# A change to a kernel

A Trainium2 kernel in raw Bass. Each change is traced through the code before it is run; then its result is given, and at the end why.

## The inputs

From the reference program:

~~~python
D_MODEL = 1024
BATCH = 1
SEQ = 256
DEPTH = 2
HEAD_DIM = 64
HEADS_PER_GROUP = 8
DILATION_GROUPS = ((128, 1), (512, 4), (2048, 16))
N_GROUPS = len(DILATION_GROUPS)
N_ATTN_HEADS = N_GROUPS * HEADS_PER_GROUP
QKV_WIDTH = N_ATTN_HEADS * HEAD_DIM
ATTN_OUT = HEADS_PER_GROUP * HEAD_DIM
CONV_WIDTH = D_MODEL
CONV_K = 3
D_FF = ((8 * D_MODEL // 3) + 127) // 128 * 128
IN_WIDTH = 3 * QKV_WIDTH + 3 * CONV_WIDTH + 2 * D_MODEL
NUM_BUCKETS = 32
MAX_DISTANCE = 2048
BLOCK = 128
N_SUB = 3
EPS = 1e-6
NEG_INF = -1e30
DEPTH_2 = 1
CHUNK = 64
N_HEADS = 16
N_KV_HEADS = 4
WINDOW = 128
WINDOW_CHUNKS = WINDOW // CHUNK
N_BUCKETS = 32
MAX_DISTANCE_2 = 128
LRU_WIDTH = D_MODEL
LRU_BLOCKS = 16
LRU_BLOCK = LRU_WIDTH // LRU_BLOCKS
CONV_WIDTH_2 = 4
LRU_C = 8.0
D_FF_2 = 2816
RMS_EPS = 1e-6
Q_W = N_HEADS * HEAD_DIM
KV_W = N_KV_HEADS * HEAD_DIM
IN_W = Q_W + 2 * KV_W + 2 * LRU_WIDTH
N_BRANCHES = 2
NEG_INF_2 = -1e30
_drawn_inputs = setup_inputs
def setup_inputs(seed=0):
    out = dict(first_inputs(seed))
    for name, value in second_inputs(seed + 1).items():
        if name != "x":
            out[name + "_2"] = value
    return out
def setup_inputs(seed=0):
    import zlib
    import numpy as np
    out = dict(_drawn_inputs(seed))
    spreads = {}
    factors = {'rg_a_b_2': 4.374, 'attn_sinks_2': 8.0, 'ffn2_post_g_2': 3.552}
    for name, (base, spread) in spreads.items():
        noise = np.random.default_rng([zlib.crc32(name.encode()), seed]).standard_normal(out[name].shape)
        drawn = base * np.exp(spread * noise) if base else spread * noise
        out[name] = __import__('jax').numpy.asarray(drawn.astype(out[name].dtype))
    for name, factor in factors.items():
        out[name] = (out[name] * factor).astype(out[name].dtype)
    return out
~~~

## The kernel

This version passes the check below. Parts that the changes do not touch are left out, as marked.

~~~python
import itertools
import math
from contextlib import ExitStack
import concourse.bass as bass
from concourse import mybir
F32 = mybir.dt.float32
F32R = mybir.dt.float32r
ALU = mybir.AluOpType
ACT = mybir.ActivationFunctionType
AX = mybir.AxisListType.X
P = 128
T = 256
D = 1024
KC = D // P
FF = 2816
UC = 256
NG = FF // UC
DEPTH = 2
HD = 64
QKV = 1536
EPS = 1e-6
NEG = -1e30
ADA_UNITS = 3 * D // UC
STAGES = ("ffn", "mix1", "ffn", "ffn", "mix1", "ffn", "ffn", "mix2", "ffn")
UNITS = {"ffn": 3 * NG, "mix1": 48, "mix2": 34}
BASE = [sum(UNITS[k] for k in STAGES[:s]) for s in range(len(STAGES))]
# ... lines 27 to 33 stand in the diff
CONV_AT = (2, 8, 14, 20)
TAIL_AT1, TAIL_AT2 = 30, 14
V_ADA = 0
V_NORM = 72
V_C = 120
V_CONV = 200
V_FINAL = 248
V_G2 = 256
V_CONV2 = 304
V_CONVB2 = 336
V_BA = 344
V_BX = 352
V_LAM = 360
V_BG = 368
def up_unit(i, kh):
    return kh if i == 0 else 3 * i - 1 + kh
def down_unit(i):
    return 3 * i + 4 if i < NG - 1 else 3 * NG - 1
LATE = down_unit(NG - 3)
HALVED = (0, 1, BASE[6] + 1)
def finished(n):
    s = max(q for q in range(len(STAGES)) if BASE[q] <= n)
    k = n - BASE[s]
    if STAGES[s] != "ffn" or s == 6 or not LATE <= k <= LATE + 2:
        return n + 1
    return BASE[s] + (LATE + 3 if k == LATE else k)
def is_up(s, k):
    return STAGES[s] == "ffn" and k not in [down_unit(i) for i in range(NG)]
def slot_tables():
    slot, prev, full, last, free = [], [], [], {}, {}
    raws = [16, 16, 16]
    for s, kind in enumerate(STAGES):
        for k in range(UNITS[kind]):
            n = len(slot)
            if kind == "ffn" and k % 4 == 3 or kind != "ffn" and k == UNITS[kind] - 2:
                c = 3
            else:
                c = min(range(3), key=lambda q: free.get(q, -1))
            slot.append(c)
            prev.append(last.get(c, -1))
            last[c] = n
            free[c] = n + 3.5 if kind == "ffn" and k == LATE and s != 6 else n
            raws[n % 3] += 32 if is_up(s, k) else 16
            full.append(raws[n % 3])
    return slot, prev, full
SLOT, PREV, RAW_FULL = slot_tables()
BLOCKS = (((1, 0), (0, 0), (2, 0), (0, 1)), ((0, 0), (1, 1), (0, 1), (2, 1)))
def width(s):
    return (1 + s % 2) * P
def chunk_of(hu):
    return hu // 3 - 1 if hu % 3 == 2 and hu >= 5 else None
def ada_no(p, u):
    return u - 8 if p == 0 else 4 + (p - 1) * ADA_UNITS + u
def ffn_ada(s):
    phases = {0: (0, 8, 1, 8), 2: (3, 0, 3, 10), 3: (3, 10, 4, 8)}
    if s not in phases:
        return [None] * NG, [None] * NG
    p0, u0, p1, u1 = phases[s]
    units = [(p0, u) for u in range(u0, 12 if p1 > p0 else u1)] + [(p1, u) for u in range(u1 if p1 > p0 else 0)]
    units = iter(units)
    mid, end = [None] * NG, [None] * NG
    for i in range(1, NG):
        mid[i] = next(units) if s or i > 1 else None
        end[i] = next(units) if s == 0 and i in (5, 7, 9) else None
    return mid, end
TWICE = [ada_no(*u) for u in ffn_ada(0)[1] if u]
def ada_full(n):
    return n + 2 - sum(k < n for k in TWICE)
MIX_ADA = (1, 3, 5, 6, 8, 10, 12, 14, 16)
TAIL_ADA = (0, 1, 3, 5, 7, 9, 11)
def mix_ada(s):
    return [(s, u) for u in range(8, 12)] + [(s + 1, u) for u in range(6)]
BARE = (5, 7)
def stat_events():
    ev = [("n", 0, t) for t in range(2)]
    for s in range(NORMS):
        first = "f" if s == 5 else "p"
        if s in BARE or s == 8:
            ev += [(first, s, t) for t in range(2)]
            ev += [("n", s + 1, t) for t in range(2)] if s < 8 else []
# ... lines 114 to 137 left out
def build(nc, a, out):
    ctx = ExitStack()
    with ctx:
        def sb(name, shape, dt=F32, where=None):
            return (where or ctx).enter_context(nc.sbuf_tensor(name, shape, dt))
        def sem(name):
            return ctx.enter_context(nc.semaphore(name))
        scr1 = nc.dram_tensor("bias_lines_1", (COPIES, 41 * 256), F32, kind="Internal").ap()
# ... lines 146 to 195 left out
        with ExitStack() as r:
# ... lines 197 to 200 left out
            lines = sb("lines", [16, 6, 384], F32, r)
# ... lines 202 to 209 left out
            mL1 = sb("mL1", [P, KC, T], F32R, r)
            ya1 = sb("ya1", [P, 1024], F32, r)
            m321 = sb("m321", [P, 512], F32, r)
        with ExitStack() as r:
            oH2 = sb("oH2", [P, KC, T], F32R, r)
            oL2 = sb("oL2", [P, KC, T], F32R, r)
            with ExitStack() as rr:
                q2 = sb("q2", [P, KC, T], F32, rr)
                k2 = sb("k2", [P, 2, T], F32, rr)
                k2s = sb("k2s", [P, 2, T], F32, rr)
                v2 = sb("v2", [P, 2, T], F32, rr)
            with ExitStack() as rr:
                mH2 = sb("mH2", [P, KC, T], F32R, rr)
                mL2 = sb("mL2", [P, KC, T], F32R, rr)
                ya2 = sb("ya2", [P, 512], F32, rr)
                m322 = sb("m322", [P, 512], F32, rr)
        with ExitStack() as r:
            xn_a = sb("xn_a", [P, D], F32, r)
            ub_a = sb("ub_a", [P, KC, P], F32, r)
            ada_b = sb("ada_second", [P, 2 * D], F32, r)
            final_b = sb("final_b", [P, D], F32, r)
            ub_first = sb("ub_first", [P, KC, P], F32, r)
            xn_b = sb("xn_b", [P, D], F32, r)
            ub_b = sb("ub_b", [P, KC, P], F32, r)
        ada_b = ada_b[:, :].rearrange("p (k f) -> p k f", k=KC)
        xc, gl, ra, ig, lt, lw = (acc[:, i * 512:(i + 1) * 512] for i in range(6))
        S2 = S[:, :, 0:2 * 257]
        B2 = B[:, :, 0:2 * 257].rearrange("p r (g n) -> p r g n", g=2)
        def gate_home2(kind, j):
            return f2 if kind == "gc" else f3 if j % 2 else f1
        def weights_t(s, b0, b1):
            return pT[:, s % 2 * 768 + b0 * P:s % 2 * 768 + b1 * P]
        def weights_block(s, b):
            return weights_t(s, b, b + 1)
        def logits2(s):
            w = width(s) + 1
            return S2[:, s % 2, 0:2 * w].rearrange("p (g n) -> p g n", g=2)
        wrg = raw[:, 3, :].rearrange("p (g c f) -> p g c f", g=2, c=KC)
        def norm_tiles(A):
            return (xn_a, ub_a) if A in (1, 4, 7, 8) else (xn_b, ub_b)
        def gains(A):
            if A < 6:
                return nsc[:, :], modt[:, 0:8]
            g = V_G2 + 16 * (A - 6)
            return vec[:, g:g + 8], None
        def raw_of(n):
            return raw[:, n % 3, :]
        def parts_of(n):
            c = SLOT[n]
            return (hi[:, c, :], lo[:, c, :]) if c < 3 else (w3[:, 0, :], w3[:, 1, :])
        hs = f3[:, :].rearrange("p (t f) -> p t f", t=2)
        sg = f1[:, :].rearrange("p (t f) -> p t f", t=2)
        PA = ctx.enter_context(nc.psum_tensor("PA", [P, 1024], F32))
        PB = ctx.enter_context(nc.psum_tensor("PB", [P, 1024], F32))
        PC = ctx.enter_context(nc.psum_tensor("PC", [P, 2048], F32))
        prod = [PA[:, 0:512], PA[:, 512:1024], PC[:, 1536:2048]]
        both = [PA[:, :], PC[:, 0:1024], PC[:, 1024:2048]]
        MOD = PB[:, 256:272]
        ADA_ROWS = [PB[:, 0:P], PB[:, 512:512 + P]]
        cs_wide = f1[:, 0:KC * 32].rearrange("p (k m) -> p k m", k=KC)
        MOD_ROWS = PB[:, 512:1024]
        MOD_COLS = PB[:, 0:512]
        SC = PC[:, 0:1024]
        PT = PB[:, 0:768]
        PT1 = PB[:, :].rearrange("p (e b q) -> p b e q", e=2, b=8)
        OB = PC[:, 1024:1280]
        RA = PB[:, 512:1024]
        RX = PC[:, 1536:2048]
        def first_ada(n):
            home = raw[:, n, :] if n < 4 else early[:, (1, 2, 4, 5)[n - 4], :]
            return home.rearrange("p (k f) -> p k f", k=KC)
        gate_hi = oH1[:, :, :].rearrange("p c t -> p (c t)")
        gate_lo = oL1[:, :, :].rearrange("p c t -> p (c t)")
        def pair(i):
            return PB if i % 2 else PA
        def turned(i):
            return pair(i)[:, :].rearrange("p (t x) -> p t x", t=2)[:, :, 0:UC].rearrange("p t (f q) -> p t f q", f=2)
        def by_tile(h):
            return h.rearrange("p f (t q) -> p t f q", t=2)
        raw_full = [sem(f"raw_full{i}") for i in range(4)]
# ... lines 290 to 295 stand in the diff
        hi_done, lo_done, unit_done = sem("hi_done"), sem("lo_done"), sem("unit_done")
        gu0_done, d_done = sem("gu0_done"), sem("d_done")
        sil_done, h32_done, hT_done = sem("sil_done"), sem("h32_done"), sem("hT_done")
        hH_done, hL_done = sem("hH_done"), sem("hL_done")
        x_in, x_done, sq_done, std_done = sem("x_in"), sem("x_done"), sem("sq_done"), sem("std_done")
        xn_done, tn_done, ua_done, ud_done = sem("xn_done"), sem("tn_done"), sem("ua_done"), sem("ud_done")
        nh_done, nl_done = sem("nh_done"), sem("nl_done")
        rs_done = sem("rs_done")
        gc_done = sem("gc_done")
        mod_done, mods_rdy = sem("mod_done"), sem("mods_rdy")
        mod_rowed, mod_copied = sem("mod_rowed"), sem("mod_copied")
        gate_h, gate_l = sem("gate_h"), sem("gate_l")
        gb_full, gate_mm, gate_rdy, fin_full = sem("gb_full"), sem("gate_mm"), sem("gate_rdy"), sem("fin_full")
        v_done, qa_done, qk_done = sem("v_done"), sem("qa_done"), sem("qk_done")
        b_full = [sem(f"b_full{i}") for i in range(2)]
        line_full = [sem(f"line_full{i}") for i in range(3)]
        sc_done, sc_free = sem("sc_done"), sem("sc_free")
        lg_done, ex_done, t_done = sem("lg_done"), sem("ex_done"), sem("t_done")
        nm_done, pt_done, av_done = sem("nm_done"), sem("pt_done"), sem("av_done")
        oh_done, ol_done = sem("oh_done"), sem("ol_done")
        cv_act, c32_done, cH_done = sem("cv_act"), sem("c32_done"), sem("cH_done")
        sg_done, m32_done = sem("sg_done"), sem("m32_done")
        mH_done, mL_done = sem("mH_done"), sem("mL_done")
        c_full, c_turned = sem("c_full"), sem("c_turned")
        in_full, rel_full, ones_rdy = sem("in_full"), sem("rel_full"), sem("ones_rdy")
        const_done, rowsT, vec_done, cs_done = sem("const_done"), sem("rowsT"), sem("vec_done"), sem("cs_done")
        lines_mm, lines_sb, lines_out = sem("lines_mm"), sem("lines_sb"), sem("lines_out")
        v2_done, v2_out, v2_in = sem("v2_done"), sem("v2_out"), sem("v2_in")
        rows_out, rows_in = sem("rows_out"), sem("rows_in")
        xc_done, rg_mm, gl_done = sem("xc_done"), sem("rg_mm"), sem("gl_done")
        lru_a, lru_v = sem("lru_a"), sem("lru_v")
        wrg_zero, wrg_full, sink_full = sem("wrg_zero"), sem("wrg_full"), sem("sink_full")
        b_rdy, kq_done, ks_done, cp_done = sem("b_rdy"), sem("kq_done"), sem("ks_done"), sem("cp_done")
        lam_a, lam_v = sem("lam_a"), sem("lam_v")
        out_full = sem("out_full")
        ada_v = a["ada_w"].rearrange("l (k p) f -> l p k f", p=P)
        wg_v = a["ffn_w_gate"].rearrange("l j (k p) f -> (l j) p k f", p=P)
        wu_v = a["ffn_w_up"].rearrange("l j (k p) f -> (l j) p k f", p=P)
        wd_v = a["ffn_w_down"].rearrange("l j (i f p) d -> (l j) i p f d", p=P, f=2)
        win_v = a["w_in"].rearrange("l (k p) f -> l p k f", p=P)
        wco_v = a["w_conv_out"].rearrange("l (k p) f -> l p k f", p=P)
        wao_v = a["w_attn_out"].rearrange("l (k p) f -> l p k f", p=P)
        wo_v = a["w_o"].rearrange("l (k p) f -> l p k f", p=P)
        ffn2_v = [tuple([a[f"ffn{n}_w1_2"].rearrange("l (k p) f -> l p k f", p=P),
                         a[f"ffn{n}_w3_2"].rearrange("l (k p) f -> l p k f", p=P),
                         a[f"ffn{n}_w2_2"].rearrange("l (i f p) d -> l i p f d", p=P, f=2)])
                  for n in (1, 2)]
        win2_v = a["w_in_2"].rearrange("l (k p) f -> l p k f", p=P)
        wgate2_v = a["w_gate_2"].rearrange("l (k p) f -> l p k f", p=P)
        wlru_v = a["w_lru_out_2"].rearrange("l (k p) f -> l p k f", p=P)
        wao2_v = a["w_attn_out_2"].rearrange("l (k p) f -> l p k f", p=P)
        wo2_v = a["w_o_2"].rearrange("l (k p) f -> l p k f", p=P)
        TAIL1 = [("ga", 0), ("ga", 1), ("ya", 0), ("gc", 0), ("yc", 0), ("gc", 1), ("yc", 1),
                 ("ga", 2), ("ga", 3), ("ya", 1), ("gc", 2), ("yc", 2), ("gc", 3), ("yc", 3)]
        TAIL2 = [(k, j) for j in range(4) for k in ("ga", "gc", "ya", "yc")]
        TAIL2 = TAIL2[:2] + TAIL2[4:5] + TAIL2[2:4] + TAIL2[5:]
        def tail_banks(tail, wide):
            n, out_ = 0, []
            for kind, j in tail:
                if kind == "ya" and wide:
                    out_.append(PC[:, 0:1024])
                else:
                    out_.append(prod[n % 3])
                    n += 1
            return out_
        BANK1, BANK2 = tail_banks(TAIL1, True), tail_banks(TAIL2, False)
        def parts(s):
            hp = s // 2
            kv = hp // 2
            return [(q2, hp, e * HD, k2 if kv % 2 == e else k2s, kv // 2, kv * HD)
                    for e in range(2)]
        def own_lines(h, g):
            return bass.AP(scr1.tensor, (h * 5 + g) * 256, [[41 * 256 + P // COPIES, COPIES], [1, P // COPIES], [1, P]])
        def lines_no(l, h):
            return l * (3, 3, 2)[h % 3] + h // 3 + 1
        def in_order(v, Aq, t):
            return v[..., t::2] if Aq == 7 else v[..., t * P:(t + 1) * P]
        def d_ready(eng, s, t, h):
            if (t, h) == (1, 1):
                eng.wait_ge(unit_done, BASE[s] + UNITS[STAGES[s]])
# ... lines 376 to 379 left out
        def _(sp):
# ... lines 381 to 399 left out
            def load_ada(unit):
# ... lines 401 to 405 left out
                if n in TWICE:
                    if n == TWICE[0]:
                        sp.wait_ge(lines_out, LINES_OUT)
# ... lines 409 to 432 left out
                for i in range(NG - 2):
                    up(i + 2, 0)
                    if i:
                        load_ada(mid[i + 1])
                    up(i + 2, 1)
                    load_ada(end[i + 2])
                    load(b + down_unit(i + 1), d_v[i + 1])
                load(b + down_unit(NG - 1), d_v[NG - 1])
                load_ada(mid[NG - 1])
            def tail(s, at, units, srcs, wo, ada):
                for n, (kind, j) in enumerate(units):
                    view, c0, w = srcs[kind]
                    load(BASE[s] + at + n, view[:, :, c0 + j * w:c0 + (j + 1) * w])
                    if ada and n - 4 in TAIL_ADA[:-1]:
                        load_ada((ada, 6 + TAIL_ADA.index(n - 4)))
                for j in range(4):
                    load(BASE[s] + at + len(units) + j, wo[:, 2 * j:2 * j + 2, :])
            def mixer(s, l):
                b = BASE[s]
                for n in range(6):
                    e = n % 2
                    load(b + n, win_v[l][:, 4 * e:4 * e + 4, 2 * QKV + n // 2 * 512:2 * QKV + (n // 2 + 1) * 512])
                    if n == 3:
                        load_ada(mix_ada(s)[0])
                for n in range(12):
                    c = n % 2 * QKV + n // 2 * UC
                    load(b + 6 + n, win_v[l][:, :, c:c + UC])
                    if n in MIX_ADA:
                        load_ada(mix_ada(s)[MIX_ADA.index(n) + 1])
                for n in range(12):
                    c = 3 * QKV + n % 3 * D + n // 3 * UC
                    load(b + 18 + n, win_v[l][:, :, c:c + UC])
                    if n + 12 in MIX_ADA:
                        load_ada(mix_ada(s)[MIX_ADA.index(n + 12) + 1])
                tail(s, TAIL_AT1, TAIL1,
                     {"ga": (win_v[l], 3 * QKV + 4 * D, UC), "ya": (wao_v[l], 0, 512),
                      "gc": (win_v[l], 3 * QKV + 3 * D, UC), "yc": (wco_v[l], 0, UC)}, wo_v[l], s + 1)
            for n in range(4):
                first_load(n)
            for l in range(DEPTH):
                ffn(3 * l, wg_v[2 * l], wu_v[2 * l], wd_v[2 * l])
                mixer(3 * l + 1, l)
                ffn(3 * l + 2, wg_v[2 * l + 1], wu_v[2 * l + 1], wd_v[2 * l + 1])
            ffn(6, *[v[0] for v in ffn2_v[0]])
            for n, c in enumerate([5, 4, 0, 6, 1, 10, 7, 2, 11, 8, 3, 12, 9]):
                load(BASE[7] + n, win2_v[0][:, :, c * UC:(c + 1) * UC])
            load(BASE[7] + 13, wgate2_v[0][:, :, D:D + UC])
            load(BASE[7] + 14, win2_v[0][:, :, 13 * UC:14 * UC])
            tail(7, TAIL_AT2 + 1, TAIL2[1:],
                 {"ga": (wgate2_v[0], D, UC), "ya": (wao2_v[0], 0, UC), "gc": (wgate2_v[0], 0, UC),
                  "yc": (wlru_v[0], 0, UC)}, wo2_v[0], None)
            ffn(8, *[v[0] for v in ffn2_v[1]])
            for t in range(2):
                for h in range(2):
                    sp.wait_ge(x_done, x_ready(8, t, h))
                    sp.dma_start(out[t * P:(t + 1) * P, h * 512:(h + 1) * 512], x[:, t, h * 512:(h + 1) * 512])\
                        .then_inc(out_full, 16)
            sp.wait_ge(out_full, 64)
        @block.gpsimd
        def _(gp):
            gp.memset(ident[:, :], 0.0).then_inc(const_done, 1)
            gp.memset(ones[:, :], 1.0).then_inc(const_done, 1)
            gp.memset(eps[:, 0:1], EPS).then_inc(const_done, 1)
            gp.memset(eps[:, 1:2], 4 * EPS).then_inc(const_done, 1)
            gp.memset(z8[:, :], 0.0).then_inc(const_done, 1)
            gp.memset(cpad[:, :, 0:4], 0.0).then_inc(const_done, 1)
            gp.wait_ge(const_done, 6)
            gp.memset(relt1[32:33, :], 1.0).then_inc(const_done, 1)
            gp.wait_ge(const_done, 7)
            gp.affine_select(out=ident[:, :], in_=ident[:, :], compare_op=ALU.not_equal, fill=1.0,
                             base=0, pattern=[[-1, P]], channel_multiplier=1).then_inc(const_done, 1)
            def load_gate(s):
                if s:
                    gp.wait_ge(x_done, x_ready(s - 1, 1, 1))
                if s < 6:
                    l, sub = divmod(s, 3)
                    src = a["ada_b"][l:l + 1, sub * 3 * D + 2 * D:sub * 3 * D + 3 * D]
                else:
                    src = a[("ffn1_post_g_2", "mix_post_g_2", "ffn2_post_g_2")[s - 6]]
                gp.dma_start(gate_b[:, :], src.to_broadcast([P, D])).then_inc(gb_full, 16)
# ... lines 513 to 525 stand in the diff
                gp.dma_start(B2[:, n % 2, :, 1:257], src).then_inc(b_full[n % 2], 16)
                if n == 0:
                    gp.wait_ge(sink_full, 16)
                if n:
                    gp.wait_ge(b_rdy, 3 * n)
                gp.tensor_copy(B2[:, n % 2, :, 0], sinks[:, 2 * n:2 * n + 2]).then_inc(b_rdy, 1)
                gp.wait_ge(b_full[n % 2], (n // 2 + 1) * 16)
                gp.wait_ge(b_rdy, 3 * n + 1)
                gp.memset(B2[0:64, n % 2, :, 1:65], NEG).then_inc(b_rdy, 1)
                gp.wait_ge(b_rdy, 3 * n + 2)
                gp.memset(B2[64:128, n % 2, :, 193:257], NEG).then_inc(b_rdy, 1)
            def load_lines(l, h):
                if h < 3:
                    gp.wait_ge(nl_done, (3 * l + 1) * 8 + 8)
                else:
                    gp.wait_ge(sc_free, l * 2 * PAIRS + 4 * ((h - 3) // 2) + 3 + (h - 3) % 2)
                for g in range(5):
                    gp.dma_start(B1[:, h % 3, g * P:(g + 1) * P], own_lines(h, g)).then_inc(line_full[h % 3], 16)
            for l in range(DEPTH):
                load_gate(3 * l + 1)
                gp.wait_ge(unit_done, BASE[3 * l + 1] + 10)
                for h in range(8):
                    load_lines(l, h)
                load_gate(3 * l + 2)
                if l == DEPTH - 1:
                    gp.dma_start(final_b[:, :], a["final_g"].rearrange("(o d) -> o d", o=1).to_broadcast([P, D]))\
                        .then_inc(fin_full, 16)
                load_gate(3 * l + 3)
            gp.wait_ge(nl_done, 6 * 8 + 8)
            gp.memset(raw[:, 3, :], 0.0).then_inc(wrg_zero, 1)
            gp.wait_ge(wrg_zero, 1)
            for g, name in enumerate(("rg_a_w_2", "rg_x_w_2")):
                v = a[name].rearrange("l (c e) i j -> (l e) i c j", e=2)
                for e in range(2):
                    gp.dma_start(wrg[e * HD:(e + 1) * HD, g, :, e * HD:(e + 1) * HD], v[e]).then_inc(wrg_full, 16)
            load_gate(7)
            for h in range(8):
                load_bias(h, (nl_done, 7 * 8 + 8) if h < 2 else (lg_done, AT2 + 2 * h - 2))
                if h == 1:
                    gp.wait_ge(v2_done, 1)
                    gp.dma_start(scr_v.rearrange("(p e) f -> p e f", e=2), m322[:, :].rearrange("p (e f) -> p e f", e=2))\
                        .then_inc(v2_out, 16)
                    gp.wait_ge(v2_out, 16)
                    gp.dma_start(v2[:, :, :], scr_v.rearrange("(t p) f -> p t f", t=2)).then_inc(v2_in, 16)
            gp.wait_ge(x_done, x_ready(6, 1, 1))
            gp.wait_ge(std_done, STAT[("n", 7, 1)] + 1)
            gp.wait_ge(xn_done, 28)
            gp.dma_start(scr_x.rearrange("(p e) d -> p e d", e=2), x[:, :, :]).then_inc(rows_out, 16)
            gp.wait_ge(rows_out, 16)
            gp.dma_start(x[:, :, :], scr_x.rearrange("(t p) d -> p t d", t=2)).then_inc(rows_in, 16)
            load_gate(8)
        @block.scalar
        def _(act):
            A = nc.scalar.activation
            def split(n):
                act.wait_ge(raw_full[n % 3], RAW_FULL[n])
                if PREV[n] >= 0:
                    act.wait_ge(unit_done, finished(PREV[n]))
                A(parts_of(n)[0], raw_of(n), ACT.Copy).then_inc(hi_done, 1)
            def after(n):
                act.wait_ge(unit_done, finished(n))
            def ones_wide():
                A(ones_w[:, :], ident[:, :], ACT.Identity, scale=0.0, bias=1.0).then_inc(ones_rdy, 1)
            def gate_high(p):
                act.wait_ge(ada_used, ada_no(p, 11) + 1)
                A(gate_hi, acc[:, 2 * D:3 * D], ACT.Copy).then_inc(gate_h, 1)
            sums = itertools.count(1)
            def row_first(e, source, ready, k):
                E = STAT[e]
                ready(0)
                A(f2[:, :], source(0), ACT.Square, accum_out=rowsq[:, E, 0:1]).then_inc(sq_done, 1)
                act.wait_ge(sq_done, next(sums))
                A(rowsq[:, E, 2:3], rowsq[:, E, 0:1], ACT.Identity, scale=k / D,
                  bias=eps[:, (0 if k == 1.0 else 1):(1 if k == 1.0 else 2)]).then_inc(sq_done, 1)
                next(sums)
            def row_second(e, source, ready, k):
                E = STAT[e]
                ready(1)
                A(f2[:, :], source(1), ACT.Square, accum_out=rowsq[:, E, 1:2]).then_inc(sq_done, 1)
                act.wait_ge(sq_done, next(sums))
# ... lines 606 to 1043 left out
        def _(dve):
# ... lines 1045 to 1061 left out
            def after(n):
                dve.wait_ge(unit_done, finished(n))
# ... lines 1064 to 1131 left out
            def normed(Aq, t):
# ... lines 1133 to 1136 left out
                elif Aq == 1:
                    dve.wait_ge(lines_out, LINES_OUT)
# ... lines 1139 to 1364 left out
                    v_ = V.tensor_scalar(L, L, rinv[:, i:i + 1], None, ALU.mult)
                v_.then_inc(nm_done, 1)
            def chunk_low(n, c, oH, oL):
                dve.wait_ge(oh_done, n + 1)
                V.tensor_tensor(oL[:, c, :], OB, oH[:, c, :].bitcast(F32), ALU.subtract)\
                    .then_inc(ol_done, 1)
            def tail(s, at, units, banks, to_gate, mH, mL, m32, ya, wide, n0, sg0, ada_, *per_chunk):
                sgn = sg0
                b = BASE[s] + at
                for n, (kind, j) in enumerate(units):
                    if n < len(per_chunk):
                        per_chunk[n]()
                    if ada_ is not None and n in TAIL_ADA:
                        ada((ada_, 5 + TAIL_ADA.index(n)))
                    after(b + n)
                    if kind in ("ga", "gc"):
                        sgn = sgn + 1
                    elif kind == "ya":
                        dve.wait_ge(sg_done, sgn)
                        if wide:
                            for e in range(2):
                                V.scalar_tensor_tensor(ya[:, e * 512:(e + 1) * 512], to_gate("ga", e)[:, :], 1.0,
                                                       banks[n][:, e * 512:(e + 1) * 512], ALU.add, ALU.mult)
                        else:
                            V.scalar_tensor_tensor(ya[:, :], to_gate("ga", j)[:, :], 1.0, banks[n], ALU.add, ALU.mult)
                    else:
                        dve.wait_ge(sg_done, sgn)
                        V.scalar_tensor_tensor(m32[:, :], to_gate("gc", j)[:, :], 1.0, banks[n], ALU.add, ALU.mult)
                        dve.drain()
                        e = (j % 2) if wide else 0
                        V.tensor_tensor(m32[:, :], m32[:, :], ya[:, e * 512:(e + 1) * 512], ALU.add)\
                            .then_inc(m32_done, 1)
                        split(b + n + 3)
                        dve.wait_ge(mH_done, n0 + j + 1)
                        V.scalar_tensor_tensor(mL[:, 2 * j:2 * j + 2, :].rearrange("p c t -> p (c t)"), m32[:, :], 0.5,
                                               mH[:, 2 * j:2 * j + 2, :].rearrange("p c t -> p (c t)").bitcast(F32),
                                               ALU.mult, ALU.subtract).then_inc(mL_done, 1)
                        dve.wait_ge(mL_done, n0 + j + 1)
                    if kind != "yc":
                        split(b + n + 3)
                split(b + len(units) + 3)
            dve.wait_ge(const_done, 8)
            V.tensor_tensor(halves2, ident[:, 0:33:32], ident[:, 64:97:32], ALU.add)
            dve.wait_ge(cs_done, 1)
            V.tensor_copy(cs_wide, cs[:, :].unsqueeze(2).to_broadcast([P, KC, 32])).then_inc(wide_rdy, 1)
            ada_copy(0)
            normed(0, 0)
            ada_copy(1)
            normed(0, 1)
            ada_copy(2)
            dve.wait_ge(rowsT, 1)
            V.tensor_copy(vec[:, :], PA[:, 0:384]).then_inc(vec_done, 1)
            ada_copy(3)
            first_mods(0)
            low_part(0, 0)
            first_lows(0, 0)
            low_part(0, 1)
            first_lows(0, 1)
            dve.wait_ge(tn_done, 3)
            for c in range(4):
                first_evict(c)
            dve.drain()
            first_lows(1, 0)
            first_lows(1, 1)
            for n in range(4, 8):
                ada_copy(n)
            first_mods(1)
            dve.wait_ge(tn_done, 4)
            first_evict(4)
            first_evict(5)
            first_lows(0, 2)
            low_part(1, 0)
            first_evict(6)
            first_evict(7)
            first_lows(0, 3)
            low_part(1, 1)
            dve.drain()
            first_lows(1, 2)
            first_lows(1, 3)
            split(2)
            def small_terms():
                V.memset(cpad[:, :, 132:133], 0.0)
                V.memset(lines[0:8, 0:5, 0:127], NEG)
                dve.wait_ge(lines_mm, 1)
                V.tensor_copy(lines[0:8, 0, 127:255], PC[0:8, 512 + 128:512 + 384:2])
                V.tensor_copy(lines[0:8, 1:4, 127:255],
                              PC[0:8, 0:1536].rearrange("p (g n) -> p g n", g=3)[:, :, 127:383:2])
                V.tensor_copy(lines[0:8, 4, 127:255], PC[0:8, 512 + 126:512 + 382:2])
                V.tensor_copy(lines[0:16, 5, :], PC[0:16, 1536:1920])
                dve.drain().then_inc(lines_sb, 1)
                dve.wait_ge(lam_a, 4)
                V.tensor_scalar(lamk[:, 4, :], lamk[:, 1, :], 1.0, None, ALU.add)
                dve.drain()
                V.tensor_scalar(lamk[:, 5, :], lamk[:, 4, :], -1.0, None, ALU.add)
                dve.drain()
                V.tensor_tensor(lamk[:, 5, :], lamk[:, 1, :], lamk[:, 5, :], ALU.subtract)
                V.reciprocal(lamk[:, 0, :], lamk[:, 4, :])
                dve.drain()
                V.tensor_tensor(lamk[:, 5, :], lamk[:, 5, :], lamk[:, 0, :], ALU.mult)
                V.tensor_tensor(lamk[:, 2, :], lamk[:, 2, :], lamk[:, 3, :], ALU.add)
                dve.drain()
                V.tensor_tensor(lamk[:, 2, :], lamk[:, 2, :], lamk[:, 5, :], ALU.add)
                dve.drain()
                V.tensor_scalar(lamk[:, 0, :], lamk[:, 2, :], -4.0, None, ALU.mult)
                V.tensor_scalar(vec[:, V_BA:V_BA + 16], vec[:, V_BA:V_BA + 16], 0.5, None, ALU.mult)
                V.tensor_scalar(vec[:, V_BG:V_BG + 16], vec[:, V_BG:V_BG + 16], 0.5, None, ALU.mult)
                dve.drain()
            def mixer(s, l):
                b = BASE[s]
                V.tensor_copy(cwl[:, :], vec[:, l * 24 + V_CONV:l * 24 + V_CONV + 24])
                for n in range(18):
                    if n == 12:
                        gates_in(s)
                    if n >= 6:
                        dve.wait_ge(qa_done, l * 12 + n - 5)
                        o = (k1 if n % 2 else q1)[:, (n - 6) // 2 * 2:(n - 6) // 2 * 2 + 2, :]
                        V.tensor_tensor(o, both[n % 3].rearrange("p (c e t) -> p c e t", c=2, e=2)[:, :, 0, :], o,
                                        ALU.add).then_inc(qk_done, 1)
                    split(b + n + 3)
                    if n == 9:
                        gate_low(s)
                    if n in MIX_ADA:
                        ada(mix_ada(s)[MIX_ADA.index(n)])
                def by_parity(m, at):
                    return cpad[:, m, at:at + 258].rearrange("p (e n) -> p e n", e=2)[:, :, 0:P]
                def conv(j, taps):
                    for tap in taps:
                        if tap:
                            dve.drain()
                        for m in range(2):
                            o = f3[:, m * T:(m + 1) * T].rearrange("p (e n) -> p e n", e=2)
                            w = cwl[:, tap * 8 + 2 * j + m:tap * 8 + 2 * j + m + 1]
                            if tap == 0:
                                V.tensor_scalar(o, by_parity(m, 3), w, None, ALU.mult)
                            elif tap == 1:
                                back = cpad[:, m, 4:4 + T].rearrange("p (e n) -> p e n", e=2)[:, ::-1, :]
                                V.scalar_tensor_tensor(o, back, w, o, ALU.mult, ALU.add)
                            else:
                                V.scalar_tensor_tensor(o, by_parity(m, 4), w, o, ALU.mult, ALU.add)
                    if taps[-1] == 2:
                        dve.drain()
                        V.tensor_tensor(f3[:, :], f3[:, :], f1[:, :], ALU.mult).then_inc(c32_done, 1)
                def conv_low(j):
                    dve.wait_ge(cH_done, l * 4 + j + 1)
                    V.tensor_tensor(cL[:, 2 * j:2 * j + 2, :].rearrange("p c t -> p (c t)"), f3[:, :],
                                    cH[:, 2 * j:2 * j + 2, :].rearrange("p c t -> p (c t)").bitcast(F32),
                                    ALU.subtract)
                def last_conv():
                    conv(3, (2,))
                    conv_low(3)
                def last_chunk():
                    chunk_low(l * 4 + 3, 3, oH1, oL1)
                for j in range(4):
                    c = b + 18 + 3 * j
                    pair_logits(l, 2 * j)
                    if j:
                        conv(j - 1, (2,))
                    pair_normalise(l, 2 * j)
                    if j:
                        conv_low(j - 1)
                    split(c + 3)
                    pair_logits(l, 2 * j + 1)
                    split(c + 4)
                    pair_normalise(l, 2 * j + 1)
                    if j:
                        chunk_low(l * 4 + j - 1, j - 1, oH1, oL1)
# ... lines 1531 to 1652 left out
        def _(pe):
# ... lines 1654 to 1675 left out
            def unit(n, o, xh, xl, nk=KC, cw=UC):
# ... lines 1677 to 1679 left out
                i.then_inc(unit_done, 1)
            def unit_both(n, o):
# ... lines 1682 to 1690 left out
                i.then_inc(unit_done, 1)
# ... lines 1692 to 1741 left out
            def ffn(s, fo, first=None):
                b = BASE[s]
                def up(i, kh, t, Aq=None, mid=None):
# ... lines 1745 to 1748 left out
                    if t:
                        m.then_inc(unit_done, 1)
# ... lines 1751 to 1757 left out
                def down(i, t, h):
# ... lines 1759 to 1764 left out
                    if (t, h) == (1, 1):
                        m.then_inc(unit_done, 1)
# ... lines 1767 to 1893 left out
            def tail(s, at, units, banks, oH, oL, wide_, first_units, nka, taken, first_yc=None):
                for n, (kind, j) in enumerate(units):
# ... lines 1896 to 1900 left out
                    elif kind == "ya" and wide_:
# ... lines 1902 to 1908 left out
                        i.then_inc(unit_done, 1)
# ... lines 1910 to 1916 left out
            def out_proj(s, mH, mL, n0):
                b = BASE[s] + UNITS[STAGES[s]] - 4
                def part(j, t):
# ... lines 1920 to 1928 left out
                    if t:
                        m.then_inc(unit_done, 1)
# ... lines 1931 to 1986 left out
            def mixer(s, l):
                b = BASE[s]
                def value(n, t, Aq=None, mid=None):
                    m = wide(b + n, pair(1 - n // 2 % 2)[:, t * 512:(t + 1) * 512], n % 2, t, n % 2 == 0, n % 2 == 1,
                             Aq, mid)
                    if t:
                        m.then_inc(unit_done, 1)
# ... lines 1994 to 2010 left out
                for j in range(4):
                    c = b + 18 + 3 * j
                    for u in range(3):
# ... lines 2014 to 2029 left out
                        half(c + u, prod[u], 1, nh, nl).then_inc(unit_done, 1)
                def last_turn(k, o):
# ... lines 2032 to 2035 left out
                    half(k, o, 1, nh, nl).then_inc(unit_done, 1)
                def last_attend(k, o):
# ... lines 2038 to 2040 left out
                    half(k, o, 1, nh, nl).then_inc(unit_done, 1)
# ... lines 2042 to 2058 left out
            values2(1, 7).then_inc(unit_done, 1)
# ... lines 2060 to 2074 left out
            for hu in range(2 * len(SPREAD)):
# ... lines 2076 to 2084 left out
                if m == 1:
                    i.then_inc(unit_done, 1)
# ... lines 2087 to 2114 left out
            def first_recurrent(k, o):
# ... lines 2116 to 2122 left out
                i.then_inc(unit_done, 1)
# ... lines 2124 to 2160 left out
~~~

## The check

Each version is built for the chip and then run in the instruction-level simulator with its race detector on. The run must end, and the outputs must be finite and agree with the reference within bounds. A version can fail by a data race, a semaphore race, a deadlock, NaN or inf, wrong values, a read of memory that it has not written, or a refusal by the build. The simulator fills memory that was never written with NaN and refuses most reads of bytes that still belong to an earlier tile.

## Change 1, to the kernel above

~~~diff
--- before.py
+++ after.py
@@ -27,7 +27,7 @@
 NORMS = len(STAGES)
 PAIRS = 8
 COPIES = 16
-LINES_OUT = 16 * (COPIES + 1)
+LINES_OUT = 32
 AT2 = 2 * PAIRS
 FIRST_ADA = (0, 1, 4, 5, 2, 3, 6, 7)
 SPREAD = ("c", "q", "g", "c", "q", "g", "c", "q", "g", "c", "ga", "g", "gc", "ga")
@@ -290,6 +290,7 @@
         ada_full2 = sem("ada_full2")
         ada_in = [sem(f"ada_in{i}") for i in range(4)]
         ada_p, ada_cp, ada_used = sem("ada_p"), sem("ada_cp"), sem("ada_used")
+        lines_spread = sem("lines_spread")
         wide_rdy, first_high = sem("wide_rdy"), sem("first_high")
         raw_half = [sem(f"raw_half{i}") for i in range(2)]
         first_low = sem("first_low")
@@ -513,13 +514,15 @@
             gp.wait_ge(unit_done, 4)
             load_gate(0)
             gp.wait_ge(lines_sb, 1)
-            for copy in range(COPIES):
-                gp.wait_ge(unit_done, 4 + copy // 3)
-                gp.dma_start(scr1[copy, 0:40 * 256].rearrange("(h g n) -> h g n", h=8, g=5)[:, :, 0:255],
-                             lines[0:8, 0:5, 0:255]).then_inc(lines_out, 16)
+            gp.dma_start(scr1[0, 0:40 * 256].rearrange("(h g n) -> h g n", h=8, g=5)[:, :, 0:255],
+                         lines[0:8, 0:5, 0:255]).then_inc(lines_out, 16)
             gp.dma_start(scr2[:, :], lines[0:16, 5, :]).then_inc(lines_out, 16)
             gp.dma_start(sinks[:, :], a["attn_sinks_2"].to_broadcast([P, 16])).then_inc(sink_full, 16)
             gp.wait_ge(lines_out, LINES_OUT)
+            gp.wait_ge(unit_done, 8)
+            gp.dma_start(scr1[1:COPIES, 0:40 * 256], scr1[0:1, 0:40 * 256].to_broadcast([COPIES - 1, 40 * 256]))\
+                .then_inc(lines_spread, 16)
+            gp.wait_ge(lines_spread, 16)
             def load_bias(n, free):
                 gp.wait_ge(*free)
                 src = bass.AP(scr2.tensor, 2 * n * 384, [[1, P], [384, 2], [1, 256]])
~~~

### Trace

**Step 1. The hunks.**
- Hunk 1: `LINES_OUT` goes from 16 * 17 = 272 to 32. It is a threshold on semaphore `lines_out`.
- Hunk 2: a new semaphore `lines_spread`.
- Hunk 3: sixteen DMAs from SBUF `lines` to DRAM `scr1`, each behind `gp.wait_ge(unit_done, 4 + copy // 3)`, become one DMA to `scr1[0]`. After `lines_out` is met, a wait on `unit_done` 8 follows, then a DRAM to DRAM DMA from row 0 of `scr1` to rows 1 to 15, with an increment of 16 on `lines_spread` and a wait for 16. The DMAs of `scr2` and `sinks` are now issued earlier.

**Step 2. Do the counts on `lines_out` add up?**
The increments are 16 from the row 0 DMA and 16 from the `scr2` DMA, 32 in all. The threshold is 32, which is the full sum. The Trainium skill's DMA page says that only the full count proves that all data landed, and that partial sums from two DMAs sharing a semaphore mislead. Here nothing is waited on short of the total, so both DMAs have finished. The printed waits are in `load_ada` (`if n == TWICE[0]`), in `normed` (`elif Aq == 1`) and on gpsimd, and all name `LINES_OUT`. None is left at 272.

**Step 3. `lines_spread`.**
It has one DMA with increment 16 and one wait for 16, used once. No other increment can meet it. It adds one semaphore.

**Step 4. Can `gp.wait_ge(unit_done, 8)` deadlock?**
The old loop waited for 4 + 15 // 3 = 9 at copy 15, before `lines_out` could reach its total. SP's load for `TWICE[0]` sat behind that total, and the old kernel ended. Now SP's wait needs only 32, which gpsimd produces after `unit_done` 4 and `lines_sb` 1. The later wait for 8 is weaker than the former 9, and no printed engine waits on `lines_spread` except gpsimd itself. No new cycle appears.

**Step 5. Did the old threshold carry an order that is lost?**
Reaching 272 implied `unit_done` >= 9; reaching 32 implies only `unit_done` >= 4. The uses that rely on it are these.
- The wait in `normed(1, t)` on VectorE guards the reuse of the `lines` region. It needs only the reads of `lines` to be finished. Both DMAs that read `lines` are in the 32, and the new DMA reads DRAM only.
- `load_ada` for `TWICE[0]` comes from `end[5]`, at trip i = 3 of SP's ffn loop. It follows loads such as `up(5, 0)` in SP's stream. Its destination and remaining waits are in lines 409 to 432, left out, so this part cannot be closed fully.
- The `sinks` DMA now starts after `unit_done` 4 instead of 9. The allocation of `sinks` is left out. Whether its bytes alias something read by units 4 to 8 is not shown.

**Step 6. Order around `scr1` in DRAM.**
Row 0 is written by the first DMA. The spread DMA reads row 0 after `gp.wait_ge(lines_out, LINES_OUT)`, so the write has landed. It writes rows 1 to 15, disjoint from row 0. The readers are the `own_lines` DMAs in `load_lines`, issued by the same engine after `gp.wait_ge(lines_spread, 16)`. This write and this read are ordered by completion, not by queue position, and no race is found.

**Step 7. Is the new DMA legal?**
The destination is `scr1[1:16, 0:10240]`, shape [15, 10240], with a row pitch of 41 * 256 = 10496 elements. The source `scr1[0:1, 0:10240].to_broadcast([15, 10240])` has the same shape with step 0. The DMA page lets a source repeat while a destination must not, and each destination element is named once. The dtype is F32 on both sides, so nothing is cast. A row is 40960 contiguous bytes, and there are 15 rows, so the descriptor count is tiny. The slowest dim of 15 confines it to at most 15 engines, which is only speed.

**Step 8. Who wrote each byte that the new DMA reads?**
The source covers elements 0 to 10239 of row 0. The only writer of row 0 is the first DMA, through `rearrange("(h g n) -> h g n", h=8, g=5)[:, :, 0:255]`, where n has 256 values. By hand:
- h = 0, g = 0: elements 0 to 254 written, 255 not.
- h = 0, g = 1: 256 to 510 written, 511 not.
- h = 4, g = 2, line 22: 5632 to 5886 written, 5887 not.
- h = 7, g = 4, line 39: 9984 to 10238 written, 10239 not.

So 40 elements of row 0 (255, 511, ..., 10239) have no printed writer. `scr1` is an `Internal` DRAM tensor, so no input fills it. The spread DMA slices `0:40 * 256` without the `[:, :, 0:255]` restriction, so it reads all 40 once for each of 15 rows. They hold the simulator's NaN for unwritten memory.

**Step 9. Did the old code read those elements?**
`own_lines(h, g)` starts at (h * 5 + g) * 256 with pattern [[10504, 16], [1, 8], [1, 128]]. Within copy c the furthest offset is 8c + 7 + 127. For c = 0 that is 134, for c = 7 it is 190, and for c = 15 it is 254. Element 255 is never touched. The old writes also stopped at `lines[0:8, 0:5, 0:255]`, because `small_terms` fills only 0:127 and 127:255. Hence nothing in the old `scr1` path reads an unwritten element; the new DMA is the first to do so.

**Step 10. Does the NaN reach an output?**
By step 9 the readers of rows 0 to 15 stay within 0 to 254 of each line. Those positions in rows 1 to 15 equal row 0's, which equal `lines`, the same values as before. So wrong values or NaN in an output do not follow. The only question is whether the DMA's own read of 40 unwritten DRAM elements is refused. The check lists a read of memory the version has not written as a failure, and this read is certain on every schedule. The Trainium skill does not say how a plain copy of such bytes is treated.

**Step 11. `scr2`.**
`lines[0:16, 5, :]` is wholly written by `V.tensor_copy(lines[0:16, 5, :], PC[0:16, 1536:1920])` before `lines_sb`. `load_bias` reaches at most 127 + 255 = 382 of 384 in each line. Both ends are covered.

**Step 12. Weighing.**
Counts, completion order and shapes hold. The open places are the earlier `sinks` DMA and the SP load, both resting on unseen lines and at most possible faults. The certain one is the spread DMA reading `scr1[0, 255]` and its 39 siblings, never written. If the simulator lets a DMA carry such bytes, the result would be correct, since no consumer reads them. The forecast is a refusal at that DMA as a read of unwritten memory, with real room for a pass.

Verdict before the run: it reads memory that it has not written, or goes out of bounds (chance of passing: 36 in 100).

### Result

The version produced NaN or inf.

~~~text
NonfiniteError: bias_lines_1 has 600 nan elements, 0.390625%
~~~

## Trying a fix

Step 8 found it. The message's 600 elements are its 40 unwritten elements of row 0 times 15 rows; 600 is 0.390625% of 15 * 40 * 256 = 153600. `bias_lines_1` is `scr1`. The spread must copy only columns 0:255 of each line, as the first DMA does.

~~~diff
--- before.py
+++ after.py
@@ -521,5 +521,7 @@
             gp.wait_ge(lines_out, LINES_OUT)
             gp.wait_ge(unit_done, 8)
-            gp.dma_start(scr1[1:COPIES, 0:40 * 256], scr1[0:1, 0:40 * 256].to_broadcast([COPIES - 1, 40 * 256]))\
+            gp.dma_start(scr1[1:COPIES, 0:40 * 256].rearrange("c (g n) -> c g n", g=40)[:, :, 0:255],
+                         scr1[0:1, 0:40 * 256].rearrange("c (g n) -> c g n", g=40)[:, :, 0:255]
+                         .to_broadcast([COPIES - 1, 40, 255]))\
                 .then_inc(lines_spread, 16)
             gp.wait_ge(lines_spread, 16)
~~~

Both sides become 15 by 40 by 255, and every source element was written by the row 0 DMA, so no NaN is read. `own_lines` never reaches column 255 of a line. Counts and waits stay the same. The remaining risks are the build's handling of the three-dimensional broadcast and a fault that the early stop hid, such as the earlier `sinks` load or the SP load behind the lower threshold. A pass is likely. Chance of passing: 82 in 100.

The patched version passed the check.

The run confirms that the patched version passes, with the three-dimensional broadcast; it was not run on a chip. The patch cures the fault: the spread DMA names only elements that the row 0 DMA wrote, and adds no wait. It keeps the single write, the spread and the 32 threshold. It gives up whole-row runs of 40960 bytes for 40 runs of 1020 bytes in each row.

## Why change 1 failed

The deciding rule comes from the task's check: never-written memory is NaN. The run shows that NaN in the copy within the internal `scr1` fails, although no output would hold it. Both sides of that DMA lie in `scr1` and have 153600 elements, so the message does not tell whether the read or the write was tested. Before the change, `[:, :, 0:255]` stood on all sixteen writes and no DMA read a whole line of `scr1`.

Only the checker objects. A chip would carry leftover bytes into places that nothing loads. That is settled by the code, not run on a chip.

The trace in hindsight. Step 8 decided it, and step 9 rightly shows that no load reaches element 255.

One step misjudges how the fault surfaces. Step 12 forecasts "a refusal at that DMA as a read of unwritten memory", while the result was NaN or inf.

Step 5 left the earlier `sinks` DMA and SP's load open because they rested on left-out lines. The patched version keeps both, and the 32 threshold, and passes, so the simulator finds no fault there. The chip was not run.

To carry over. When many partial writes are replaced by one write and a copy of the whole range, compare the copied range element by element with what was written, padding included; padding that no consumer reads still fails a check for NaN on the way.
